# A change to a kernel

A Trainium2 kernel in raw Bass. Each change is traced through the code before it is run; then its result is given, and at the end why.

## The inputs

From the reference program:

~~~python
D_MODEL = 1024
BATCH = 1
SEQ = 256
DEPTH = 1
DEC_BATCH = 8
DEC_SEQ = 1
PAST_LEN = 2048
PAGE_SIZE = 128
MIX_W = D_MODEL
CONV_W = MIX_W // 2
CONV_GROUPS = 4
CONV_K = 3
RET_W = MIX_W // 2
RET_HEADS = 4
RET_HD = RET_W // RET_HEADS
RET_CHUNK = 128
ROPE_BASE = 10000.0
PROJ_W = 3 * CONV_W + 4 * RET_W
N_EXPERTS = 32
TOP_K = 4
D_FF = D_MODEL
SWIGLU_LIMIT = 7.0
SWIGLU_ALPHA = 1.702
EXPERT_BLOCK = 128
RMS_EPS = 1e-6
GN_EPS = 1e-5
kernel_name = "hymba_conv_retention_moe_step"
_drawn_inputs = setup_inputs
def setup_inputs(seed: int = 0) -> dict:
    key = jax.random.key(seed)
    ks = jax.random.split(key, 20)
    f32 = jnp.float32
    nrm = lambda k, s, sc: jax.random.normal(k, s, f32) * sc
    return {
        "x_prompt": nrm(ks[0], (BATCH, SEQ, D_MODEL), 1.0),
        "x_sample": nrm(ks[1], (DEC_BATCH, DEC_SEQ, D_MODEL), 1.0),
        "state_conv": nrm(ks[2], (DEPTH, DEC_BATCH, CONV_K - 1, CONV_W), 1.0),
        "state_ret": nrm(ks[3], (DEPTH, DEC_BATCH, RET_HEADS, RET_HD, RET_HD), 0.5),
        "norm_mix": 1.0 + nrm(ks[4], (DEPTH, D_MODEL), 0.02),
        "w_in": nrm(ks[5], (DEPTH, D_MODEL, PROJ_W), D_MODEL ** -0.5),
        "conv_w": nrm(ks[6], (DEPTH, CONV_K, CONV_W), CONV_K ** -0.5),
        "ret_norm": 1.0 + nrm(ks[7], (DEPTH, RET_W), 0.02),
        "w_out": nrm(ks[8], (DEPTH, MIX_W, D_MODEL), MIX_W ** -0.5),
        "norm_ffn": 1.0 + nrm(ks[9], (DEPTH, D_MODEL), 0.02),
        "w_router": nrm(ks[10], (DEPTH, D_MODEL, N_EXPERTS), D_MODEL ** -0.5),
        "b_router": nrm(ks[11], (DEPTH, N_EXPERTS), 0.01),
        "w_up": nrm(ks[12], (DEPTH, N_EXPERTS, D_MODEL, 2 * D_FF), D_MODEL ** -0.5),
        "b_up": nrm(ks[13], (DEPTH, N_EXPERTS, 2 * D_FF), 0.01),
        "w_down": nrm(ks[14], (DEPTH, N_EXPERTS, D_FF, D_MODEL), D_FF ** -0.5),
        "b_down": nrm(ks[15], (DEPTH, N_EXPERTS, D_MODEL), 0.01),
        "norm_final": 1.0 + nrm(ks[16], (D_MODEL,), 0.02),
    }
def setup_inputs(seed=0):
    import zlib
    import numpy as np
    out = dict(_drawn_inputs(seed))
    spreads = {}
    factors = {'ret_norm': 4.154, 'b_router': 2.799, 'b_up': 8.0, 'b_down': 22.117, 'norm_final': 8.176}
    for name, (base, spread) in spreads.items():
        noise = np.random.default_rng([zlib.crc32(name.encode()), seed]).standard_normal(out[name].shape)
        drawn = base * np.exp(spread * noise) if base else spread * noise
        out[name] = __import__('jax').numpy.asarray(drawn.astype(out[name].dtype))
    for name, factor in factors.items():
        out[name] = (out[name] * factor).astype(out[name].dtype)
    return out
~~~

## The kernel

This version passes the check below. Parts that the changes do not touch are left out, as marked.

~~~python
from contextlib import ExitStack
import concourse.bass as bass
from concourse import mybir
F32 = mybir.dt.float32
BF16 = mybir.dt.bfloat16
I32 = mybir.dt.int32
U32 = mybir.dt.uint32
ALU = mybir.AluOpType
ACT = mybir.ActivationFunctionType
AX = mybir.AxisListType
P = 128
D = 1024
SEQ = 256
NS = 8
T = SEQ + NS
# ... lines 16 to 18 left out
HD = 128
CHUNK = 128
PROJ = 7 * 512
E = 32
TOP = 4
FF = 1024
KT = D // P
CAP = 64
OVER = -(-T // CAP)
# ... lines 28 to 30 left out
GN_EPS = 1e-5
W = 256
UC = 4
DC = 2
# ... lines 35 to 41 stand in the diff
TOK = [(0, 128), (128, 128), (256, NS)]
FIRST_IN = (0, 2, 1)
XC, GB, GC, Q, K, V, G = range(7)
ORDER = [K, Q, V, GC, XC, G, GB]
def hybrid_layer(nc, x_prompt, x_sample, state_conv, state_ret, norm_mix, w_in, conv_w, ret_norm, w_out,
                 norm_ffn, w_router, b_router, w_up, b_up, w_down, b_down, norm_final,
# ... lines 48 to 55 left out
    with ExitStack() as top:
# ... lines 57 to 60 left out
        def sem(name):
            return top.enter_context(nc.semaphore(name))
# ... lines 63 to 65 left out
        ident = sb("ident", [P, P])
# ... lines 67 to 72 left out
        shared = sb("shared", [P, HEADS * (SEQ + 2)])
# ... lines 74 to 81 left out
        tri_b = sb("tri_b", [P, 2, P], BF16)
# ... lines 83 to 86 left out
        bank = top.enter_context(nc.psum_tensor("bank", [P, 8, 512], F32))
# ... lines 88 to 128 left out
        with ExitStack() as ph:
# ... lines 130 to 138 left out
            kr = carve(0, HEADS, T)
            rope = carve(0, 2, T)
# ... lines 141 to 144 left out
            mix_in = carve(1, KT, T)
            tmp = carve(1, HEADS, T)
            xi = carve(1, HEADS, CHUNK)
            w_rt = lay(6176, KT, E)
            xnt = lay(0, KT, T)
            square = lay(5280, 7, P)
            qr = lay(2112, HEADS, T)
            vt = lay(3168, HEADS, T)
            sg = lay(4224, HEADS, T)
# ... lines 154 to 158 left out
            small = lay(6704, 16)
# ... lines 160 to 170 left out
            filled = h_tok[:, 2, 512:640].bitcast(BF16)
            rstd_row = h_tok[:, 0, 0:T]
# ... lines 173 to 177 left out
            diag = h_tok[:, 1, 0:T]
            ones = h_tok[:, 1, 512:512 + P]
            g_pairs = k_tok[0:4, 0, 0:2, :].rearrange("p h e -> p (h e)")
            g_fours = k_tok[0:2, 1, :, :].rearrange("p h e -> p (h e)")
            nc_t = lay(6592, HEADS, 2 + NS)
# ... lines 183 to 189 stand in the diff
            C1 = (3, 6)
            stack = lay(6432, E)
# ... lines 192 to 194 left out
            decay = square[:, DECAY:DECAY + HEADS, :]
            x_in = [sem(f"x_in{c}") for c in range(CT)]
# ... lines 197 to 204 stand in the diff
            g_chain = sem("g_chain")
            ssq_done = sem("ssq_done")
            diag_ready = sem("diag_ready")
            rows_t = sem("rows_t")
# ... lines 209 to 215 stand in the diff
            xt_dve = sem("xt_dve")
            proj_psum = sem("proj_psum")
# ... lines 218 to 220 left out
            kv_tok_psum = sem("kv_tok_psum")
            kv_tok = sem("kv_tok")
# ... lines 223 to 231 stand in the diff
            o_ready = sem("o_ready")
# ... lines 233 to 239 stand in the diff
            v_mid_ready = sem("v_mid_ready")
# ... lines 241 to 259 left out
            top_ready = sem("top_ready")
# ... lines 261 to 267 stand in the diff
            xn_zero = sem("xn_zero")
# ... lines 269 to 277 stand in the diff
            logit = rt[:, 0:CT * E].rearrange("p (c e) -> p c e", c=CT)
# ... lines 279 to 306 left out
            spread = lay(2624, 2, SEQ + 32)
            gt = lay(6304, T)[P - E:P]
# ... lines 309 to 315 left out
            half_in = [sem(f"half_in{i}") for i in range(HALVES + 1)]
# ... lines 317 to 375 left out
            H, Y, X, HT, C = 0, 2, 3, 4, 6
# ... lines 377 to 391 left out
            def greatest_load(eng):
                eng.wait_ge(counted, 1)
                return eng.value_load(most[0:1, 0:1], min_val=0, max_val=T)
            def each_overflow(eng, greatest, body, at_round=None, after=None):
                k = eng.alloc_register(f"rounds_{eng.engine.name}")
                eng.reg_mov(k, 0)
                with eng.If(greatest > CAP):
                    with eng.Fori(1, OVER) as r:
                        if at_round is not None:
                            at_round(r)
                        with eng.Fori(0, E) as e:
                            count = eng.value_load(counts[0:1, bass.ds(e, 1)], min_val=0, max_val=T)
# ... lines 404 to 410 left out
            def _(sp):
                sp.dma_start(x_tok[:, 0, :], x_prompt[0, 0:P]).then_inc(x_in[0], 16)
                sp.dma_start(x_tok[:, 1, :], x_prompt[0, P:SEQ]).then_inc(x_in[1], 16)
# ... lines 414 to 421 left out
                sp.dma_start(square[:], c_square[:, 1:8, :]).then_inc(const_in, 16)
# ... lines 423 to 428 left out
                for j in range(2, 2 * len(ORDER) + 4):
# ... lines 430 to 439 left out
                    if j >= 3:
# ... lines 441 to 444 left out
                            store_states(sp)
# ... lines 446 to 458 stand in the diff
                sp.wait_ge(hs_copied, 4)
# ... lines 460 to 473 left out
                for s in range(RING, LAST):
                    if s < RING + HALVES:
# ... lines 476 to 495 left out
                sp.dma_start(g_fin[:], norm_final.rearrange("(a d) -> a d", a=1)
                             .partition_broadcast(P)[:, 0, :]).then_inc(late_in, 16)
# ... lines 498 to 512 left out
            def _(pool):
                pool.memset(minus_half[:], -0.5).then_inc(g_chain, 1)
                chain = [1]
                def root(out, in_, eps, n):
                    chain[0] += 1
                    pool.tensor_scalar(out, in_, eps, None, ALU.add).then_inc(g_chain, 1)
                    pool.wait_ge(g_chain, chain[0])
                    return pool.tensor_tensor(out, out, minus_half[0:n].broadcast_to(list(out.shape)), ALU.pow)
                def scale(summed, at):
                    for i, c in enumerate(FIRST_IN):
                        n = TOK[c][1]
                        pool.wait_ge(summed, i + 1)
                        root(small[0:n, at + 3 + c:at + 4 + c], small[0:n, at + c:at + c + 1], RMS_EPS, n).then_inc(scale_ready, 1)
# ... lines 526 to 528 left out
                def summed_squares(out, a, b):
                    chain[0] += 1
                    pool.tensor_tensor(small[:, out:out + 1], small[:, a:a + 1], small[:, b:b + 1], ALU.add).then_inc(g_chain, 1)
# ... lines 532 to 534 left out
                root(small[:, 9:10], small[:, 9:10], RMS_EPS, P).then_inc(scale_ready, 1)
                pool.wait_ge(ssq2, 3)
                root(small[0:NS, 11:12], small[0:NS, 8:9], RMS_EPS, NS).then_inc(scale_ready, 1)
# ... lines 538 to 540 left out
                pool.tensor_scalar(small[:, 7:8], small[:, 7:8], RMS_EPS, None, ALU.add).then_inc(g_chain, 1)
# ... lines 542 to 544 left out
                pool.tensor_tensor(small[:, 10:11], small[:, 10:11], minus_half[:], ALU.pow).then_inc(scale_ready, 1)
# ... lines 546 to 551 left out
                def last_root(c0, c1, i):
                    pool.wait_ge(fin_ssq, c1)
                    pool.tensor_tensor(st[:, 6 + c0:6 + c1], st[:, c0:c1], st[:, 3 + c0:3 + c1], ALU.add).then_inc(fin_chain, 1)
# ... lines 555 to 561 left out
            def _(pe):
                def turn(out, in_, n):
                    return pe.transpose(out, in_, ident[0:n, 0:n])
# ... lines 565 to 571 stand in the diff
                turn(bank[:, 2, 0:8], rows[0:8, :], 8).then_inc(norm_turned, 1)
                for i, c in enumerate(FIRST_IN):
# ... lines 574 to 582 left out
                def project(j):
                    for m in range(4):
# ... lines 585 to 598 left out
                        for k in range(KT):
# ... lines 600 to 604 left out
                            mm = pe.matmul(bank[:, i % 4, 0:T], w_ring[:, slot, k, m % 2 * P:(m % 2 + 1) * P],
# ... lines 606 to 608 left out
                def run(j):
                    for _ in project(j):
# ... lines 611 to 617 stand in the diff
                    next(first)
                pe.wait_ge(rows_in, 16 * 6)
# ... lines 620 to 647 left out
                for c in range(2):
                    for h in range(HEADS):
# ... lines 650 to 663 stand in the diff
                        pe.wait_ge(s1_ready, 2)
                    for h in range(HEADS):
# ... lines 666 to 670 left out
                    mm.then_inc(o_psum, 1)
                run(5)
                pe.wait_ge(s2_ready, 1)
# ... lines 674 to 680 stand in the diff
                    pe.wait_ge(dev_ready, h + 1)
                    pe.matmul(bank[:, 4 + h, 0:T], square[:, MEAN, :], vt[:, h, :],
# ... lines 683 to 705 left out
                def out_quarter(q, late, ks=range(4)):
                    for a in ks:
                        k = a if late else 4 + a
                        mm = pe.matmul(bank[:, C1[q], 0:W], mix_in[:, k, P:SEQ], wo_slot[2 + late][:, a, q * W:(q + 1) * W],
# ... lines 710 to 712 left out
                def out_samples(i):
                    n, late = i // 2, i % 2
                    for a in range(4):
                        k = a if late else 4 + a
                        for g in range(4):
                            mm = pe.matmul(bank[32 * g:32 * g + NS, 4, n * P:(n + 1) * P], mix_in[:, k, SEQ:T],
# ... lines 719 to 726 left out
                def part_logits(c, ks):
                    n = TOK[c][1]
                    at = P if c == 2 else 0
                    for k in ks:
                        g = k % 4
                        mm = pe.matmul(bank[g * E:(g + 1) * E, PART[c], at:at + n], w_rt[:, k, :], h_t[c][:, k, 0:n],
# ... lines 733 to 735 left out
                def logits(c):
                    n = TOK[c][1]
                    b, at = LOGIT[c]
                    mm = pe.matmul(bank[0:n, b, at:at + E], parts[c], stack, start=True, stop=(c != 1))
                    if c != 1:
                        mm.then_inc(lg_psum, 1)
                def whole_logits(ks):
                    b, at = LOGIT[1]
                    for k in ks:
                        mm = pe.matmul(bank[:, b, at:at + E], h_t[1][:, k, :], w_rt[:, k, :], start=False, stop=(k == KT - 1))
                    if KT - 1 in ks:
                        mm.then_inc(lg_psum, 1)
                def turn_bias(js):
                    for j in js:
                        mm = pe.transpose(bank[:, BUP[j // 4], j % 4 * 2 * E:(j % 4 + 1) * 2 * E],
                                          x_tok[BU[0]:P, 2, j:j + KT * P - KT + 1:KT], ident[BU[0]:P, BU[0]:P])
                    return mm
                def rank(c, which, of, start, stop):
                    return pe.matmul(bank[:, RANK[c], 0:E], tri_b[:, which, :],
# ... lines 755 to 763 left out
                pe.wait_ge(h0_ready, 2)
# ... lines 765 to 771 stand in the diff
                logits(0)
# ... lines 773 to 775 left out
                for k in range(KT):
                    mm = turn(bank[:, HTS, k * NS:(k + 1) * NS], h_tok[0:NS, 2, k * P:(k + 1) * P], NS)
# ... lines 778 to 783 left out
                pe.wait_ge(mask_ready, 1)
# ... lines 785 to 791 stand in the diff
                pe.wait_ge(ht_act, 4)
# ... lines 793 to 805 left out
                rank(2, EVERY, 0, False, True).then_inc(rank_psum, 1)
                def keep_clock(count):
                    for _ in range(count):
                        pe.matmul(bank[:, BUP[0], W:2 * W], xn_p[:, 0, 0, 0:P], xn_p[:, 0, 0, 0:W], start=True, stop=True)
                def gather_first(parts, halves, start, stop):
                    for p in halves:
                        for i, (marks, rows) in enumerate(parts):
                            for half in range(2):
                                at = half * 512 + p * W
                                mm = pe.matmul(bank[half * CAP:(half + 1) * CAP, C1[p], 0:W], marks, rows[:, at:at + W],
# ... lines 816 to 822 stand in the diff
                pe.wait_ge(third, 1)
                gather_first([(pick_b[:, 0, :], xn_p[:, 0, a, :]) for a in range(3)], range(2), True, False)
                rank(1, EVERY, 0, True, False)
                rank(1, EVERY, 2, False, False)
# ... lines 827 to 829 left out
                keep_clock(2)
# ... lines 831 to 833 left out
                keep_clock(1)
# ... lines 835 to 838 left out
                def count_marks():
                    for i, c in enumerate((0, 2, 1)):
                        mm = pe.matmul(bank[:, COUNT, W:W + E], tri_b[:, EVERY, :], mask[:, c, :], start=(i == 0), stop=(i == CT - 1))
                    mm.then_inc(rank_psum, 1)
                def turn_first(p):
                    for j in (2 * p, 2 * p + 1):
                        at = j // 2 * 2 * P + j % 2
                        mm = pe.transpose(bank[:, C1[p], j % 2 * P:(j % 2 + 1) * P], xg[:, at:at + 2 * P - 1:2], ident[:])
                    return mm
# ... lines 848 to 855 stand in the diff
                        pe.wait_ge(spread_copied, n)
# ... lines 857 to 865 left out
                    for i, (marks, rows) in enumerate(parts):
                        for half in range(2):
                            mm = pe.matmul(bank[half * CAP:(half + 1) * CAP, X, :], marks, rows[:, half * 512:(half + 1) * 512],
                                           start=(i == 0), stop=(i == len(parts) - 1))
                    mm.then_inc(xg_psum, 1)
                def turn_x(n):
                    pe.wait_ge(xg_copied, n + 1)
                    for j in range(4):
                        mm = pe.transpose(bank[:, X, j * P:(j + 1) * P], xg[:, j:j + 4 * P - 3:4], ident[:])
                    mm.then_inc(xt_psum, 1)
                def turn_marks(n, gathered):
# ... lines 877 to 880 left out
                    for c, (t0, m) in enumerate(TOK):
                        mm = pe.transpose(bank[:, X, t0:t0 + m], gated_pick[0:m, c, :], ident[0:m, 0:m])
# ... lines 883 to 891 left out
                def turn_h(n):
# ... lines 893 to 895 left out
                    for j in range(KT):
                        mm = pe.transpose(bank[:, HT + j // 4, j % 4 * P:(j % 4 + 1) * P], h_rows[:, j * P:(j + 1) * P],
                                          ident[:])
# ... lines 899 to 908 left out
                def combine(n, c):
# ... lines 910 to 946 left out
                    if fold:
                        for half in range(2):
                            for g in range(4):
                                mm = pe.matmul(bank[0:m, C + half, g * P:(g + 1) * P], ident[:, 32 * g:32 * g + m],
# ... lines 951 to 979 left out
                def await_half(s, half):
                    halved = RING - 1 <= s < RING + HALVES
# ... lines 982 to 986 left out
                def ups(n):
# ... lines 988 to 997 left out
                    for j in range(KT):
# ... lines 999 to 1005 left out
                        elif s < HALVES:
                            mm.then_inc(half_used, 1)
                        if j == 0 and n == 1:
                            turn_h(0)
# ... lines 1010 to 1017 stand in the diff
                            turn_x(n + 1)
# ... lines 1019 to 1022 left out
                        if j == 6 and n == 0:
                            pe.wait_ge(bu_ready, 2)
                            pe.wait_ge(gates_ready, 1)
                            for c, (t0, m) in enumerate(TOK):
                                mm = pe.transpose(bank[0:E, C, t0:t0 + m], gates[0:m, c, :], ident[0:m, 0:m])
# ... lines 1028 to 1031 left out
                def downs(n):
# ... lines 1033 to 1035 left out
                    for i in range(KT // 2):
# ... lines 1037 to 1041 left out
                        elif s < HALVES:
# ... lines 1043 to 1093 left out
            def _(act):
                act.dma_start(ident[:], c_square[:, 0, :]).then_inc(ident_in, 16)
                act.dma_start(rows[0:8, :], norm_mix.rearrange("a (k p) -> (a k) p", p=P)).then_inc(norm_in, 16)
                act.dma_start(x_tok[0:NS, 2, :], x_sample.rearrange("b s d -> (b s) d")).then_inc(x_in[2], 16)
                for i, c in enumerate(FIRST_IN):
# ... lines 1099 to 1102 left out
                    nc.scalar.activation(junk[0:n], x_tok[0:n, c, :].rearrange("p (a b) -> p a b", a=4), ACT.Square,
                                         scale=D ** -0.5, accum_out=small[0:n, c:c + 1]).then_inc(ssq_done, 1)
                act.wait_ge(rstd_spread, 1)
                nc.scalar.activation(rstd_row, bank[:, 4, 0:T], ACT.Copy).then_inc(rstd_spread, 1)
                def out(j, dst, fn=ACT.Copy):
                    for m in range(4):
                        act.wait_ge(proj_psum, 4 * j + m + 1)
                        nc.scalar.activation(dst[:, m, :], bank[:, m, 0:T], fn).then_inc(proj_out, 1)
# ... lines 1111 to 1126 left out
                for b in range(4):
                    act.wait_ge(kv_tok_psum, b + 1)
                    for h in range(HEADS):
                        dst = k_tok[:, b, h, :] if b < 2 else v_tok[:, (b - 2) * HEADS + h, :]
                        ins = nc.scalar.activation(dst, bank[:, 4 + b, h * HD:(h + 1) * HD], ACT.Copy,
                                                   scale=zeta[:, h:h + 1] if b < 2 else 1.0)
                    ins.then_inc(kv_tok, 1)
                out(3, mix_in[:, 0:4])
                act.wait_ge(rotated, 3)
                for c in range(2):
                    act.wait_ge(o_psum, c + 1)
                    nc.scalar.activation(tmp[:, :, c * P:(c + 1) * P],
                                         bank[:, 4 + c, :].rearrange("p (h n) -> p h n", h=HEADS),
                                         ACT.Copy).then_inc(o_ready, 1)
# ... lines 1141 to 1147 stand in the diff
                                         bias=small[:, 14:15]).then_inc(std_ready, 1)
                act.wait_ge(ncv_psum, 1)
                nc.scalar.activation(nc_rows, bank[0:2 + NS, 4, :], ACT.Copy).then_inc(ncv_rows, 1)
                def square_rows(c, a, b, into):
                    rows = TOK[c][1]
                    nc.scalar.activation(sg_flat[0:rows, 1024 - (b - a):1024], h_tok[0:rows, c, a:b], ACT.Square,
                                         scale=D ** -0.5, accum_out=small[0:rows, into:into + 1]).then_inc(ssq2, 1)
# ... lines 1155 to 1158 left out
                def normalize(i, c, dst):
                    n = TOK[c][1]
                    act.wait_ge(scale_ready, CT + i + 1)
                    nc.scalar.activation(dst, h_tok[0:n, c, :], ACT.Copy,
                                         scale=small[0:n, 9 + c:10 + c]).then_inc(xn_ready, 1)
# ... lines 1164 to 1185 left out
                nc.scalar.activation(h_t[2], bank[:, HTS, 0:KT * NS].rearrange("p (k t) -> p k t", k=KT),
# ... lines 1187 to 1214 left out
                act.wait_ge(bu_psum, 1)
# ... lines 1216 to 1219 left out
                for b in range(2):
                    nc.scalar.activation(bias_up[:, :, :, 4 * b:4 * b + 4].rearrange("p e h j -> p j h e"),
                                         bank[:, BUP[b], 0:KT * E].rearrange("p (j h e) -> p j h e", h=2, e=E),
# ... lines 1223 to 1226 left out
                def gather_out(n):
# ... lines 1228 to 1230 left out
                    nc.scalar.activation(xg[:], bank[:, X, :], ACT.Copy).then_inc(xg_copied, 1)
                def spread_out(n):
# ... lines 1233 to 1235 left out
                    nc.scalar.activation(spread[:, n % 2 if isinstance(n, int) else 0, 0:T], bank[:, X, 0:T],
# ... lines 1237 to 1266 left out
                for n in range(E):
# ... lines 1268 to 1273 left out
                    if n == 0:
                        act.wait_ge(gt_psum, 1)
                        nc.scalar.activation(gt[:], bank[0:E, C, 0:T], ACT.Copy).then_inc(gt_ready, 1)
# ... lines 1277 to 1323 left out
            def _(dve):
                chain = [0]
                def link(ins):
                    chain[0] += 1
# ... lines 1328 to 1338 stand in the diff
                    dve.wait_ge(xt_psum1, count)
# ... lines 1340 to 1343 left out
                    weigh_norm(x_raw[:, 4 * half:4 * half + 4, 0:P], XT[0][half], 4 * half, 4 * half + 4, P, 1 + half)
# ... lines 1345 to 1351 stand in the diff
                    dve.wait_ge(scale_ready, i + 1)
                    ts(diag[0:n, t0:t0 + n], ident[0:n, 0:n], small[0:n, 3 + c:4 + c], None, ALU.mult).then_inc(diag_ready, 1)
                dve.wait_ge(rstd_spread, 2)
                dve.wait_ge(xt_dve, 5)
                tt(xnt[:], x_raw[:], rstd_row.rearrange("p (a t) -> p a t", a=1).broadcast_to([P, KT, T]),
                   ALU.mult).then_inc(xt_dve, 1)
                for m in range(4):
                    dve.wait_ge(proj_psum, m + 1)
                    tt(kr[:, m, :], bank[:, m, 0:T], rstd_row, ALU.mult).then_inc(proj_out, 1)
                dve.wait_ge(const_in, 16 * 5)
                dve.wait_ge(vec_ready, 1)
                def rotate(t, scaled):
                    cos = rope[:, 0:1, :].broadcast_to([P, HEADS, T])
                    sin = rope[:, 1:2, :].broadcast_to([P, HEADS, T])
# ... lines 1366 to 1368 left out
                    if scaled:
                        link(tt(t[:, :, :], t[:, :, :], tmp[:, :, :], ALU.add))
                        ts(t[:, :, :], t[:, :, :], HD ** -0.5, None, ALU.mult).then_inc(rotated, 1)
                        dve.wait_ge(rotated, 1)
                    else:
                        tt(t[:, :, :], t[:, :, :], tmp[:, :, :], ALU.add).then_inc(rotated, 1)
# ... lines 1375 to 1383 left out
                dve.wait_ge(proj_out, 12)
# ... lines 1385 to 1399 stand in the diff
                    stt(out=out, in0=total.rearrange("p (g a) -> p g a", a=1).broadcast_to([P, n, HD]), scalar=-1.0 / HD,
                        in1=in_, op0=ALU.mult, op1=ALU.add).then_inc(done, 1)
# ... lines 1402 to 1408 left out
                stt(out=state, in0=state, scalar=route[:, E + CT + HEADS * NS:E + CT + HEADS * NS + 1], in1=outer,
                    op0=ALU.mult, op1=ALU.add).then_inc(snew, 1)
# ... lines 1411 to 1417 stand in the diff
                    if i:
                        dve.wait_ge(summed, i)
                    tt(outer[:, 0:d] if d > 1 else o_part.rearrange("p (a e) -> p a e", a=1), outer[:, 0:d],
                       outer[:, d:2 * d], ALU.add).then_inc(summed, 1)
# ... lines 1422 to 1424 left out
                for m in range(4):
                    dve.wait_ge(proj_out, 16)
                    dve.wait_ge(proj_psum, 16 + m + 1)
                    tt(u_pad[:, m, 2:SEQ + 2], mix_in[:, m, 0:SEQ], bank[:, m, 0:SEQ], ALU.mult).then_inc(v_chain, 1)
                    tt(u_s[:, m, :], mix_in[:, m, SEQ:T], bank[:, m, SEQ:T], ALU.mult).then_inc(xc_used, 1)
# ... lines 1430 to 1436 stand in the diff
                nc.vector.tensor_copy(nc_t[:, :, 0:2], u_pad[:, :, SEQ:SEQ + 2])
                nc.vector.tensor_copy(nc_t[:, :, 2:2 + NS], u_s[:]).then_inc(ncv_ready, 1)
                dve.wait_ge(o_psum, 2)
                dve.wait_ge(s1_ready, 3)
                for h in range(HEADS):
                    ins = stt(out=state1[:, h, :], in0=state1[:, h, :], scalar=float(gammas[h][1]),
                              in1=bank[:, 7, h * P:(h + 1) * P], op0=ALU.mult, op1=ALU.add)
                ins.then_inc(s2_ready, 1)
                cw = lambda j, m: vec[:, 12 + j * 4 + m:13 + j * 4 + m]
                past = vec[:, 24:88].rearrange("p (b j m) -> p j m b", b=NS, j=2)
                def tap(j):
                    for m in range(4):
                        if j == 0:
                            ts(mix_in[:, m, 0:SEQ], u_pad[:, m, 0:SEQ], cw(0, m), None, ALU.mult).then_inc(v_chain, 1)
                            ts(mix_in[:, m, SEQ:T], past[:, 0, m, :], cw(0, m), None, ALU.mult).then_inc(v_chain, 1)
                            continue
                        stt(out=mix_in[:, m, 0:SEQ], in0=u_pad[:, m, j:j + SEQ], scalar=cw(j, m),
                            in1=mix_in[:, m, 0:SEQ], op0=ALU.mult, op1=ALU.add).then_inc(v_chain, 1)
                        src = past[:, 1, m, :] if j == 1 else u_s[:, m, :]
                        stt(out=mix_in[:, m, SEQ:T], in0=src, scalar=cw(j, m), in1=mix_in[:, m, SEQ:T],
                            op0=ALU.mult, op1=ALU.add).then_inc(v_chain, 1)
                    chain[0] += 8
# ... lines 1459 to 1465 stand in the diff
                for h in range(HEADS):
# ... lines 1467 to 1472 left out
                def gate_conv(m):
                    dve.wait_ge(proj_psum, 24 + m + 1)
                    tt(mix_in[:, m, :], mix_in[:, m, :], bank[:, m, 0:T], ALU.mult).then_inc(gated, 1)
# ... lines 1476 to 1486 left out
                def add_rows(c, b, count, at, done):
                    dve.wait_ge(wo_psum, count)
                    tt(h_tok[:, c, at], bank[:, b, 0:at.stop - at.start], x_tok[:, c, at], ALU.add).then_inc(done, 1)
# ... lines 1490 to 1495 left out
                def choose(i, c):
                    n = TOK[c][1]
                    dve.wait_ge(lg_psum, i + 1)
# ... lines 1499 to 1505 stand in the diff
                    link(nc.vector.max_index(idx8[:, c, :], top8[:, c, :], logit[:, c, :]))
                    link(tt(onehot[:, c], iota.rearrange("p (a e) -> p a e", a=1).broadcast_to([P, TOP, E]),
                            idx8[:, c, 0:TOP].rearrange("p (k a) -> p k a", a=1).broadcast_to([P, TOP, E]), ALU.is_equal))
                    ins = nc.vector.tensor_reduce(mask[:, c, :], onehot[:, c].rearrange("p k e -> p e k"), AX.X, ALU.max)
                    if c == 2:
                        link(ins)
                        ins = tt(mask[:, c, :], mask[:, c, :], route[:, E + c:E + c + 1].broadcast_to([P, E]), ALU.mult)
                    ins.then_inc(mask_ready, 1)
                    tt(gate[:, c, :], top[:, c, :], top8[:, c, 0:1].broadcast_to([P, TOP]), ALU.subtract).then_inc(top_ready, 1)
                def place_tokens(i, c):
                    dve.wait_ge(mask_ready, i + 1)
                    dve.wait_ge(rank_psum, i + 1)
                    link(stt(out=rankm[:, c, :], in0=bank[:, RANK[c], 0:E], scalar=1.0,
                             in1=mask[:, c, :], op0=ALU.add, op1=ALU.mult))
                    if c == 2:
                        for a in (32, 64):
                            ins = nc.vector.tensor_copy(rankm[a:a + NS, 2, :], rankm[0:NS, 2, :])
                        link(ins)
# ... lines 1524 to 1536 left out
                tt(h_tok[0:NS, 2, :], h_tok[0:NS, 2, :], x_tok[0:NS, 2, :], ALU.add).then_inc(h2_ready, 1)
# ... lines 1538 to 1556 left out
                def gate_tables():
                    dve.wait_ge(exp_ready, CT)
                    link(nc.vector.tensor_reduce(gsum, gate, AX.X, ALU.add))
# ... lines 1560 to 1563 left out
                    nc.vector.tensor_reduce(gates[:], prod.rearrange("p c k e -> p c e k"), AX.X, ALU.add).then_inc(gates_ready, 1)
                def loads():
                    dve.wait_ge(rank_psum, CT + 1)
                    link(nc.vector.tensor_copy(counts[:], bank[:, COUNT, W:W + E]))
                    nc.vector.tensor_reduce(most[:], counts[:], AX.X, ALU.max).then_inc(counted, 1)
# ... lines 1569 to 1582 left out
                def x_out(n):
# ... lines 1584 to 1586 left out
                    tt(xs[:, n % 2 if isinstance(n, int) else 0].rearrange("p (h j) s -> p j h s", h=2),
                       bank[:, X, :].rearrange("p (j h s) -> p j h s", j=4, h=2),
                       vec[:, 104:112].rearrange("p (h j a) -> p j h a", h=2, a=1).broadcast_to([P, 4, 2, CAP]),
                       ALU.mult).then_inc(xs_ready, 1)
                def bias_clamp(n, e):
# ... lines 1592 to 1596 left out
                    tt(hb[:].rearrange("p h j s -> p j h s"),
                       bank[:, HT:HT + 2, :].rearrange("p a (j h s) -> p (a j) h s", h=2, s=CAP),
                       bias_up[:, e, :, :].rearrange("p a h j -> p j h a").broadcast_to([P, KT, 2, CAP]),
                       ALU.add).then_inc(biased, 1)
# ... lines 1601 to 1603 left out
                def activate(n, used, out=av):
                    dve.wait_ge(clamped, n + 1)
                    dve.wait_ge(lin_ready, n + 1)
                    stt(out=hb[:, 1], in0=hb[:, 1], scalar=1.0, in1=hb[:, 0],
                        op0=ALU.add, op1=ALU.mult).then_inc(lin_used, 1)
# ... lines 1609 to 1613 left out
                def add(q, c, b=C):
# ... lines 1615 to 1620 left out
                    if c == 2 and isinstance(q, int) and q < CT * FOLD:
                        tt(sums, sums, bank[:, b:b + 2, 0:P], ALU.add).then_inc(comb_added, 1)
                        return
                    rows = h_tok[0:m, c, :].rearrange("p (a b) -> p a b", a=2)
                    tt(rows, rows, bank[0:m, b:b + 2, :], ALU.add).then_inc(comb_added, 1)
                def add_bias(c):
# ... lines 1627 to 1630 left out
                    tt(rows, rows, bank[0:m, C:C + 2, :], ALU.add).then_inc(bias_added, 1)
# ... lines 1632 to 1645 left out
                for n in range(E):
# ... lines 1647 to 1657 left out
                    if n >= 2:
                        add(CT * (n - 2), 0)
                    if n < E - 1:
                        x_out(n + 1)
                    if n == 0:
                        loads()
                        nc.vector.memset(sums, 0.0)
                        nc.vector.memset(spread[:, :, T:SEQ + 32], 0.0).then_inc(v_chain, 1)
                        chain[0] += 1
                        dve.wait_ge(v_chain, chain[0])
                    if n >= 2:
                        add(CT * (n - 2) + 1, 1)
                        add(CT * (n - 2) + 2, 2)
# ... lines 1671 to 1676 left out
                for c in range(CT):
                    add(CT * (E - 2) + c, c, CL[c % 2])
                def add_last(p, c):
# ... lines 1680 to 1685 left out
                    tt(rows, rows, bank[0:m, b:b + 2, 0:256], ALU.add).then_inc(comb_added, 1)
# ... lines 1687 to 1691 left out
                for c in range(CT):
                    add_last(1, c)
                    if c == 1:
                        dve.wait_ge(fin_part, CT)
                        ts(st[:, 0:CT], st[:, 0:CT], RMS_EPS, None, ALU.add).then_inc(fin_eps, 1)
                def next_ranks(r):
                    ts(rankm[:], rankm[:], -float(CAP), None, ALU.add).then_inc(ranks_moved, 1)
                    dve.wait_ge(ranks_moved, r)
                    dve.sem_inc(dve_passed, 1)
                def overflow(e, k):
# ... lines 1702 to 1707 left out
                    for c in range(CT):
                        add(CT + CT * n + c, c)
                def weigh_again(k):
                    dve.wait_ge(comb_added, k * CT + SUMS)
                    dve.wait_ge(fin_weighted, CT)
                    for c in range(CT):
                        ins = weigh(c)
                    ins.then_inc(weighed_again, 1)
                    dve.wait_ge(weighed_again, 1)
                    dve.wait_ge(fin_redone, CT)
                    ts(st[:, 0:CT], st[:, 0:CT], RMS_EPS, None, ALU.add).then_inc(weighed_again, 1)
# ... lines 1719 to 1723 left out
def shape_constants():
# ... lines 1725 to 1728 left out
    sq[:, 1] = np.triu(np.ones((P, P)), 1)
# ... lines 1730 to 1741 left out
    at = np.concatenate([np.arange(SEQ), np.full(NS, 2048)]).astype(f)
    ang = (at[None, :] * inv[:, None]).astype(f)
    rope = np.zeros((P, 2, T), f)
# ... lines 1745 to 1749 left out
    for c in range(CT):
        route[:, E + c] = np.arange(P) + c * P < T
# ... lines 1752 to 1756 left out
_INS = ["x_prompt", "x_sample", "state_conv", "state_ret", "norm_mix", "w_in", "conv_w", "ret_norm", "w_out",
        "norm_ffn", "w_router", "b_router", "w_up", "b_up", "w_down", "b_down", "norm_final"]
_OUTS = [(1, SEQ, D), (NS, 1, D), (1, 1, 2, CONV_W), (1, 1, HEADS, HD, HD), (1, NS, 2, CONV_W),
# ... lines 1760 to 1778 left out
~~~

## The check

Each version is built for the chip and then run in the instruction-level simulator with its race detector on. The run must end, and the outputs must be finite and agree with the reference within bounds. A version can fail by a data race, a semaphore race, a deadlock, NaN or inf, wrong values, a read of memory that it has not written, or a refusal by the build. The simulator fills memory that was never written with NaN and refuses most reads of bytes that still belong to an earlier tile.

## Change 1, to the kernel above

~~~diff
--- before.py
+++ after.py
@@ -35,7 +35,7 @@
 CPR = UC + DC
 FIRST = CPR + 1
 RING = 10
-HALVES = 2
+HALVES = 10
 PAIRED = (4, 28)
 SPLIT = 16
 LAST = E * CPR
@@ -183,7 +183,7 @@
             nc_rows = shared[0:2 + NS, 0:CONV_W]
             b_rt = lay(6720, E)
             UPPER, MEAN, ONES, DECAY = 0, 1, 2, 3
-            HTS, COUNT, BUP = 4, 7, (7, 2)
+            HTS, COUNT, BUP = 4, 5, (7, 2)
             PART, LOGIT, RANK = (1, 1, 1), ((0, 0), (1, W), (7, 0)), (4, 4, 5)
             ABOVE, EVERY = 0, 1
             HT0, HT1 = (5, 7), (5, 0, 2)
@@ -197,8 +197,7 @@
             const_in = sem("const_in")
             ident_in = sem("ident_in")
             rows_in = sem("rows_in")
-            misc_in = sem("misc_in")
-            b_rt_in = sem("b_rt_in")
+            router_in = sem("router_in")
             state_in = sem("state_in")
             win = [sem(f"win{s}") for s in range(2)]
             v_chain = sem("v_chain")
@@ -209,7 +208,6 @@
             vec_ready = sem("vec_ready")
             norm_in = sem("norm_in")
             norm_turned = sem("norm_turned")
-            fill_ready = sem("fill_ready")
             xt_psum1 = sem("xt_psum1")
             win_half = sem("win_half")
             rstd_spread = sem("rstd_spread")
@@ -223,9 +221,8 @@
             s_tok_psum = sem("s_tok_psum")
             s_tok = sem("s_tok")
             s_packed = sem("s_packed")
-            sc_psum = sem("sc_psum")
+            sc_kv_psum = sem("sc_kv_psum")
             sc_ready = sem("sc_ready")
-            kv_psum = sem("kv_psum")
             s1_ready = sem("s1_ready")
             s2_ready = sem("s2_ready")
             o_psum = sem("o_psum")
@@ -233,7 +230,6 @@
             snew = sem("snew")
             parts_in = sem("parts_in")
             summed = sem("summed")
-            os_psum = sem("os_psum")
             gn_psum = sem("gn_psum")
             first_half = sem("first_half")
             dev_ready = sem("dev_ready")
@@ -261,7 +257,6 @@
             exp_ready = sem("exp_ready")
             mask_ready = sem("mask_ready")
             rank_psum = sem("rank_psum")
-            tri_ready = sem("tri_ready")
             bu_in = sem("bu_in")
             bu_psum = sem("bu_psum")
             bu_ready = sem("bu_ready")
@@ -269,9 +264,9 @@
             xn_ready = sem("xn_ready")
             xc_used = sem("xc_used")
             gated = sem("gated")
-            w_rt_ready = sem("w_rt_ready")
+            router_ready = sem("router_ready")
             scale_ready = sem("scale_ready")
-            eps_ready = sem("eps_ready")
+            fills_ready = sem("fills_ready")
             state1_out = sem("state1_out")
             state_out = sem("state_out")
             rt = qr[:, :, :].rearrange("p h n -> p (h n)")[:, CT * TOP * E:]
@@ -446,13 +441,13 @@
                         if j % 2 and k < FIRST - 1:
                             sp.dma_start(ring_a[:, k, :], chunk_src(stream[k])).then_inc(landed[k], 16)
                         if j == 3:
-                            sp.dma_start(w_rt[:], w_router[0].rearrange("(k p) e -> p k e", p=P)).then_inc(misc_in, 16)
+                            sp.dma_start(w_rt[:], w_router[0].rearrange("(k p) e -> p k e", p=P)).then_inc(router_in, 16)
                         if j == 17:
                             sp.wait_ge(state_out, 16)
                             sp.dma_start(ring_a[:, FIRST - 1, :], chunk_src(stream[FIRST - 1])).then_inc(landed[FIRST - 1], 16)
                             sp.wait_ge(o_psum, 2)
                             sp.dma_start(b_down_sb, b_down[0]).then_inc(late_in, 16)
-                sp.dma_start(b_rt[:], b_router.partition_broadcast(P)[:, 0, :]).then_inc(b_rt_in, 16)
+                sp.dma_start(b_rt[:], b_router.partition_broadcast(P)[:, 0, :]).then_inc(router_in, 16)
                 for half, p0 in enumerate(BU):
                     sp.dma_start(x_tok[p0:p0 + E, 2, :], b_up[0, :, half * FF:(half + 1) * FF]).then_inc(bu_in, 16)
                 sp.dma_start(conv_sample[0, :, 0, :], state_conv[0, :, 1, :]).then_inc(out_done, 16)
@@ -565,7 +560,7 @@
                 def keep_warm(count):
                     for _ in range(count):
                         pe.matmul(bank[:, 1, 0:2 * P], filled[:, 0:P], filled, start=True, stop=True)
-                pe.wait_ge(fill_ready, 1)
+                pe.wait_ge(fills_ready, 1)
                 keep_warm(17)
                 pe.wait_ge(ident_in, 16)
                 pe.wait_ge(norm_in, 16)
@@ -611,7 +606,7 @@
                         pass
                 first = project(0)
                 next(first)
-                pe.wait_ge(eps_ready, 4)
+                pe.wait_ge(fills_ready, 5)
                 pe.wait_ge(diag_ready, CT)
                 pe.matmul(bank[:, 4, 0:T], ones, diag, start=True, stop=True).then_inc(rstd_spread, 1)
                 for _ in range(3):
@@ -650,14 +645,14 @@
                         at = slice(c * CHUNK, (c + 1) * CHUNK)
                         mm = pe.matmul(bank[:, 6 + c, h * P:(h + 1) * P], kr[:, h, at], qr[:, h, at],
                                        start=True, stop=True)
-                    mm.then_inc(sc_psum, 1)
+                    mm.then_inc(sc_kv_psum, 1)
                 run(4)
                 pe.wait_ge(sc_ready, 2)
                 for c in range(2):
                     for h in range(HEADS):
                         mm = pe.matmul(bank[:, 6 + c, h * P:(h + 1) * P], k_tok[:, c, h, :], v_tok[:, c * HEADS + h, :],
                                        start=True, stop=True)
-                    mm.then_inc(kv_psum, 1)
+                    mm.then_inc(sc_kv_psum, 1)
                 pe.wait_ge(v_mid_ready, 2)
                 for c in range(2):
                     if c == 1:
@@ -674,7 +669,7 @@
                 pe.wait_ge(o_ready, 2)
                 pe.wait_ge(o_mid_ready, 2)
                 pe.matmul(bank[:, 4, 0:HEADS * NS], o_part, route[:, E + CT:E + CT + HEADS * NS],
-                          start=True, stop=True).then_inc(os_psum, 1)
+                          start=True, stop=True).then_inc(o_psum, 1)
                 last = project(6)
                 next(last)
                 for h in range(HEADS):
@@ -765,7 +760,7 @@
                 turn_rows(0, range(4, KT), HT0[1])
                 out_rows(1, 1, (0, 1))
                 pe.wait_ge(ht_act, 2)
-                pe.wait_ge(w_rt_ready, 2)
+                pe.wait_ge(router_ready, 3)
                 part_logits(0, range(KT))
                 out_rows(1, 1, (2,))
                 pe.wait_ge(part_lg, 2)
@@ -785,7 +780,6 @@
                 logits(2)
                 pe.wait_ge(h1_ready, 1)
                 turn_rows(1, range(0, 4), HT1[0])
-                pe.wait_ge(tri_ready, 1)
                 rank(0, ABOVE, 0, True, True).then_inc(rank_psum, 1)
                 out_quarter(1, 0, (1, 2, 3))
                 out_quarter(0, 1)
@@ -816,7 +810,8 @@
                                                start=(start and i == 0), stop=(stop and i == len(parts) - 1))
                     return mm
                 pe.wait_ge(first_piece, 1)
-                keep_clock(5)
+                pe.wait_ge(bu_in, 32)
+                turn_bias(range(0, 4))
                 pe.wait_ge(ht_dve, 1)
                 whole_logits((6, 7))
                 pe.wait_ge(pick_in, 1)
@@ -848,8 +843,7 @@
                 keep_clock(2)
                 pe.wait_ge(first_half, 2)
                 turn_first(0).then_inc(first_half, 1)
-                pe.wait_ge(bu_in, 32)
-                turn_bias(range(0, 4))
+                turn_bias(range(4, 8)).then_inc(bu_psum, 1)
                 def gather(n):
                     pe.wait_ge(pick_ready, n)
                     if not isinstance(n, int):
@@ -1010,8 +1004,8 @@
                         if j == 0 and n == 0:
                             pe.wait_ge(xg_copied, 1)
                             turn_first(1).then_inc(xt_psum, 1)
+                        if j == 2 and n == 0:
                             count_marks()
-                            turn_bias(range(4, 8)).then_inc(bu_psum, 1)
                         if j == (1 if n else 4) and n < E - 1:
                             gather(n + 1)
                         if j == (3 if n else 6) and n < E - 1:
@@ -1141,7 +1135,7 @@
                 for m in range(4):
                     act.wait_ge(proj_psum, 4 * 5 + m + 1)
                     nc.scalar.activation(sg[:, m, :], bank[:, m, 0:T], ACT.Silu).then_inc(proj_out, 1)
-                act.wait_ge(eps_ready, 2)
+                act.wait_ge(fills_ready, 3)
                 for h in range(HEADS):
                     act.wait_ge(gn_psum, h + 1)
                     nc.scalar.activation(vt[:, h, :], bank[:, 4 + h, 0:T], ACT.Sqrt,
@@ -1328,11 +1322,11 @@
                     ins.then_inc(v_chain, 1)
                     dve.wait_ge(v_chain, chain[0])
                 tt, ts, stt = nc.vector.tensor_tensor, nc.vector.tensor_scalar, nc.vector.scalar_tensor_tensor
-                nc.vector.memset(filled, 1.0).then_inc(fill_ready, 1)
-                nc.vector.memset(small[:, 6:14], 0.0).then_inc(eps_ready, 1)
-                nc.vector.memset(small[:, 14:15], GN_EPS).then_inc(eps_ready, 1)
-                nc.vector.memset(diag[:, SEQ:T], 0.0).then_inc(eps_ready, 1)
-                nc.vector.memset(ones, 1.0).then_inc(eps_ready, 1)
+                nc.vector.memset(filled, 1.0).then_inc(fills_ready, 1)
+                nc.vector.memset(small[:, 6:14], 0.0).then_inc(fills_ready, 1)
+                nc.vector.memset(small[:, 14:15], GN_EPS).then_inc(fills_ready, 1)
+                nc.vector.memset(diag[:, SEQ:T], 0.0).then_inc(fills_ready, 1)
+                nc.vector.memset(ones, 1.0).then_inc(fills_ready, 1)
                 dve.wait_ge(norm_turned, 1)
                 nc.vector.tensor_copy(vec[:, 0:8], bank[:, 2, 0:8]).then_inc(norm_turned, 1)
                 def weigh_norm(out, in_, k0, k1, n, count):
@@ -1345,7 +1339,7 @@
                 weigh_norm(x_raw[:, :, SEQ:T], bank[:, 3, 0:KT * NS].rearrange("p (k t) -> p k t", k=KT), 0, KT, NS, 4)
                 for half in range(2):
                     weigh_norm(x_raw[:, 4 * half:4 * half + 4, P:SEQ], XT[1][half], 4 * half, 4 * half + 4, P, 5 + half)
-                dve.wait_ge(eps_ready, 4)
+                dve.wait_ge(fills_ready, 5)
                 dve.wait_ge(ident_in, 16)
                 for i, c in enumerate(FIRST_IN):
                     t0, n = TOK[c]
@@ -1385,15 +1379,15 @@
                 for a, src in enumerate((kr, qr, vt)):
                     nc.vector.tensor_copy(packed[:, a, :].rearrange("p (b h) -> p h b", h=HEADS),
                                           src[:, :, SEQ:T]).then_inc(s_packed, 1)
-                dve.wait_ge(misc_in, 16)
+                dve.wait_ge(router_in, 16)
                 for k in range(KT):
                     ins = ts(w_rt[:, k, :], w_rt[:, k, :], vec[:, 88 + k:89 + k], None, ALU.mult)
-                ins.then_inc(w_rt_ready, 1)
+                ins.then_inc(router_ready, 1)
                 dve.wait_ge(ident_in, 16)
                 dve.wait_ge(const_in, 16 * 5)
                 nc.vector.tensor_copy(tri_b[:, ABOVE, :], square[:, UPPER, :])
-                nc.vector.tensor_copy(tri_b[:, EVERY, :], square[:, ONES, :]).then_inc(tri_ready, 1)
-                nc.vector.tensor_reduce(stack, ident[:].rearrange("p (g e) -> p e g", e=E), AX.X, ALU.add).then_inc(w_rt_ready, 1)
+                nc.vector.tensor_copy(tri_b[:, EVERY, :], square[:, ONES, :]).then_inc(router_ready, 1)
+                nc.vector.tensor_reduce(stack, ident[:].rearrange("p (g e) -> p e g", e=E), AX.X, ALU.add).then_inc(router_ready, 1)
                 def less_mean(out, in_, total, n, done):
                     nc.vector.tensor_reduce(total, in_, AX.X, ALU.add).then_inc(done, 1)
                     dve.wait_ge(done, 1)
@@ -1411,7 +1405,7 @@
                 dve.wait_ge(snew, 1)
                 link(tt(outer, state, q_part.rearrange("p (d a) -> p d a", a=1).broadcast_to(every), ALU.mult))
                 for c in range(2):
-                    dve.wait_ge(sc_psum, c + 1)
+                    dve.wait_ge(sc_kv_psum, c + 1)
                     tt(scores[:, c], bank[:, 6 + c, :].rearrange("p (h n) -> p h n", h=HEADS), decay,
                        ALU.mult).then_inc(sc_ready, 1)
                 for i, d in enumerate((16, 8, 4, 2, 1)):
@@ -1430,7 +1424,7 @@
                 chain[0] += 4
                 dve.wait_ge(v_chain, chain[0])
                 dve.wait_ge(xc_used, 4)
-                dve.wait_ge(kv_psum, 1)
+                dve.wait_ge(sc_kv_psum, 3)
                 dve.wait_ge(parts_in, 48)
                 less_mean(state1_mid, bank[:, 6, :].rearrange("p (h n) -> p h n", h=HEADS), state_mids, HEADS, s1_ready)
                 nc.vector.tensor_copy(state1, bank[:, 6, :].rearrange("p (h n) -> p h n", h=HEADS)).then_inc(s1_ready, 1)
@@ -1459,7 +1453,7 @@
                     dve.wait_ge(v_chain, chain[0])
                 for j in range(3):
                     tap(j)
-                dve.wait_ge(os_psum, 1)
+                dve.wait_ge(o_psum, 3)
                 nc.vector.tensor_copy(tmp[:, :, SEQ:T], bank[:, 4, 0:HEADS * NS].rearrange("p (b h) -> p h b", h=HEADS)
                                       ).then_inc(o_ready, 1)
                 dve.wait_ge(o_ready, 3)
@@ -1499,7 +1493,7 @@
                     dve.wait_ge(scale_ready, CT + i + 1)
                     b, col = LOGIT[c]
                     if i == 0:
-                        dve.wait_ge(b_rt_in, 16)
+                        dve.wait_ge(router_in, 32)
                     link(stt(out=logit[0:n, c, :], in0=bank[0:n, b, col:col + E],
                              scalar=small[0:n, 9 + c:10 + c], in1=b_rt[0:n, :], op0=ALU.mult, op1=ALU.add))
                     link(nc.vector.max(top8[:, c, :], logit[:, c, :]))
~~~

### Trace

1. The hunks in order.
- `HALVES` 2→10: `half_in` gets 11 semaphores, and more ring chunks land in halves.
- `COUNT` bank 7→5.
- `misc_in` and `b_rt_in` become `router_in`; `fill_ready` and `eps_ready` become `fills_ready`.
- `sc_psum` and `kv_psum` become `sc_kv_psum`; `os_psum` joins `o_psum`.
- `tri_ready` and `w_rt_ready` become `router_ready`.
- The waits take new thresholds: fills 1, 3, 5; router_ready 3; sc_kv 1, 2, 3; o_psum 3; router_in 16, 32.
- PE loses `wait_ge(tri_ready, 1)` before `rank(0, ABOVE...)`.
- `keep_clock(5)` becomes `wait_ge(bu_in, 32)` plus `turn_bias(range(0, 4))`.
- `turn_bias(range(4, 8))`, with `bu_psum`, moves before the expert loop.
- `count_marks()` moves from j=0 to j=2 of `ups(0)`.

2. `fills_ready`. Vector increments it in program order: filled 1, small[6:14] 2, GN_EPS 3, diag tail 4, ones 5. PE's wait for 1 covers `filled`. ACT's wait for 3 covers `small[:, 14:15]`. The waits for 5 cover diag and ones. The Trainium skill's PSUM page calls the VectorE queue strict FIFO, and all five increments come from it. The old thresholds 1, 2, 4 map exactly.

3. `router_in`. Two DMAs share it, and the skill's DMA page warns that a threshold can be filled by another DMA's partial increments. Can b_rt's increments meet Vector's wait for 16 meant for w_rt? The loop is `range(2, 18)`, so j=17 runs and contains `sp.wait_ge(o_psum, 2)`. PE reaches o_psum 2 only past `pe.wait_ge(sc_ready, 2)`. Vector increments sc_ready in the scores loop, which stands after `dve.wait_ge(router_in, 16)`. So b_rt is issued only after that wait has passed. The later wait for 32 needs both in full. No mixed increment remains.

4. Does that chain now deadlock? w_rt is sent at j=3 with no dependence on b_rt, and o_psum 2 does not need the third o_psum increment. The chain is acyclic in the printed lines.

5. `router_ready`: w_rt scaling 1, second tri_b copy 2, stack 3. PE waits for 3 before `part_logits(0, ...)`, which stands before `rank(0, ABOVE...)`. The first tri_b copy precedes the second on the same in-order engine. The removed tri wait is covered by value 3.

6. `sc_kv_psum`: PE increments 1 and 2 for scores, then 3 and 4 for the two k/v products. Vector reads banks 6 and 7 for scores at 1 and 2, then bank 6 for state1 at 3. PE waits sc_ready 2 before overwriting those banks. The bank 7 read for state2 follows `wait_ge(o_psum, 2)`, and PE issues those matmuls after increment 4. MATMULs complete in program order, so the merged count is sound.

7. `o_psum`: c=0 gives 1, c=1 gives 2, and the sample matmul gives 3. ACT waits c+1, Vector waits 2 and later 3, SP waits 2. All producers are PE. The old `os_psum` 1 maps to 3.

8. `turn_bias(0..3)` early. It writes bank 7 columns 0:256, where LOGIT[2] = (7, 0) once held c=2's logits. Was that read finished? The replaced `keep_clock(5)` wrote the same bank 7 at columns 256:512 in the same place, so the bank was already an access there; the data at 0:32 must also be dead. `choose` for c=2 reads it before mask_ready reaches 2. Rank work for c=2 stands earlier on PE, through `rank(2, EVERY, 0, False, True)`, and needs that mask. Its wait is in left-out lines. The `keep_clock` calls that follow start over columns 256:512 and clear bits only, so the transposed data stays. The source rows of `x_tok` are covered by bu_in 32, and SP issues both halves with no printed wait after b_rt.

9. `turn_bias(4..7)` writes bank 2 columns 0:256. The former tenant is HT1[2] = 2, the transposed hidden rows of chunk 1. `whole_logits((6, 7))` consumes `h_t[1]` after `wait_ge(ht_dve, 1)`, before this point, so the bank has been copied out. ACT's `wait_ge(bu_psum, 1)` then sees both BUP banks complete, since all eight transposes precede the increment. Y=2 is reached only in downs, later on PE, and bu_ready 2 is waited at j=6 of ups(0).

10. `count_marks()` in bank 5 columns 256:288. Three matmuls with start on the first form one group, and rank_psum becomes CT+1. Leaving bank 7 keeps PE away from ACT's bias copy of bank 7, which can now run during ups(0). The old tenant of bank 5 is RANK[2], read by `place_tokens`; gathering used the resulting marks before this.

11. Does anything overwrite bank 5 before `loads()` reads it? H=0 suggests banks 0 and 1 for the up products, though the exact line is left out. `turn_h` writes `bank[:, HT + j // 4, ...]`, banks 4 and 5, first at j=0 of ups(1). Vector runs `x_out(1)` and then `loads()` in its n=0 pass. x_out(1) needs turn_x(1) from j=6 of ups(0), after count_marks at j=2, so the count is complete in time.

12. Is `turn_h(0)` ordered behind `loads()`? xs_ready comes from x_out(1), just before loads, so it alone does not order them. turn_h's waits (893 to 895), the writer of `h_rows` and Vector's lines 1671 to 1676 are left out. If h_rows or its scale depends on Vector work after loads, the pair is ordered; otherwise it is a bank 5 race, unless another left-out wait on PE orders it. This stays open.

13. `HALVES = 10`. The halved range in `await_half` is 9 ≤ s < 20, eleven values, matching 11 entries of `half_in`. The reuse side has `elif s < HALVES` in both ups and downs, so s = 0..9 all signal; chunks s+10 = 10..19 take the slots once each. RING + HALVES = 20 remains below chunk 22, where expert 4 of PAIRED would begin if PAIRED counts experts. The SP waits are left out.

14. Semaphores: 8 are added by `half_in` and 5 removed by the merges, net +3 against the 256 on the core, of which some are reserved. The total cannot be formed from the printed lines. No SBUF or PSUM growth appears.

15. Weighing: every merged counter keeps its producers ordered, and the router_in hazard is closed by `sp.wait_ge(o_psum, 2)`. The riskiest new access is Vector's count read in bank 5 against turn_h(0). `dve.wait_ge(rank_psum, CT + 1)` closes its producer side, while the overwrite side rests on left-out waits. No printed line proves a failure, so a narrow pass is forecast, with a data race in bank 5 as the main alternative.

Verdict before the run: it passes the check (chance of passing: 60 in 100).

### Result

The version passed the check. It also gave the right result on a Trainium2 chip.

## Why change 1 passed

A near version failed with a data race:

~~~text
PsumBankConflict: PSUM bank conflict (core 0): Activation READ(bank) and the earlier PE WRITE(bank) both use PSUM bank 7, partitions 0-31, and nothing orders them: the earlier instruction is PE instruction #549 and engine Activation is only synchronized with PE instructions through #538.
Prior Instruction I-1225 :  PE Matmult out=[dt.float32@bank_set+3840:[[4096, 128], [1, 32]]] in=[dt.bfloat16@mask_set+32:[[96, 128], [1, 32]], dt.bfloat16@tri_b_set+128:[[256, 128], [1, 128]]] start_tensor_calc=False stop_tensor_calc=True tile_size=(128, 128) tile_position=(0, 0)  update:S[rank_psum]++1
[cut]
~~~

From that version to this one:

~~~diff
--- before.py
+++ after.py
@@ -184,5 +184,5 @@
             b_rt = lay(6720, E)
             UPPER, MEAN, ONES, DECAY = 0, 1, 2, 3
-            HTS, COUNT, BUP = 4, 7, (7, 2)
+            HTS, COUNT, BUP = 4, 5, (7, 2)
             PART, LOGIT, RANK = (1, 1, 1), ((0, 0), (1, W), (7, 0)), (4, 4, 5)
             ABOVE, EVERY = 0, 1
~~~

The new order of work puts `turn_bias(range(4, 8)).then_inc(bu_psum, 1)` before the expert loop. ACT passes `act.wait_ge(bu_psum, 1)` and reads `bank[:, BUP[b], 0:KT * E]`, first bank 7 and then bank 2. PE runs on and issues `count_marks()` at `j == 2` of `ups(0)`, with no printed wait for that ACT copy in between.

What keeps the pair apart is `HTS, COUNT, BUP = 4, 5, (7, 2)`: the counts go to bank 5. In the near version `COUNT` is 7. Its message names a PE matmul reading `mask` and `tri_b` and incrementing `rank_psum`, at offset 3840 = 7 × 512 + 256. That is `bank[:, COUNT, W:W + E]`. ACT is synchronized with PE only through #538, eleven PE instructions before the write, which is #549. The message does not name instruction #538.

Disjoint columns would not help. By the Trainium skill's PSUM page, two engines on one bank and 32-partition quadrant collide at any address, and a semaphore must separate them. The printed order also puts the count write in bank 5 before its reader: `gather(1)` and `turn_x(1)` follow it on PE, and `loads()` waits for `CT + 1` on `rank_psum`.

The trace in hindsight. The forecast was right. Step 10 decided it: "Leaving bank 7 keeps PE away from ACT's bias copy of bank 7". Step 15 ranked bank 5 against `turn_h(0)` as the riskiest place, although the near run failed at bank 7.

Step 8 is false in "clear bits only": each `keep_clock` matmul also writes columns 256:512. Its conclusion that columns 0:256 stay holds.

The pass settles step 12's doubt for the simulator: the checker found no unordered pair in bank 5. It likewise found no fault in the left-out waits behind steps 8 and 13. The line that orders `turn_h(0)` after `loads()` is not printed. The semaphore total of step 14 could not be formed, and the build accepted it.

To carry over. When PE work is moved past the semaphore increment that releases another engine's PSUM read, compare the bank of each later PE write with the bank being read, whatever the columns, and look for a wait between them.
